# Transformer layer: sliding-window attention with bias and sinks, gated convolutional FFN

A Trainium2 kernel in Tile, and a series of changes to it. Each change is traced through the code, then its result is given.

The kernel runs one transformer layer over 512 tokens: normalised sliding-window attention with a relative bias and sinks, then a gated feed-forward network with a three-tap convolution. ScalarE and VectorE split most fp32 matmul operands into float32r high and low parts, and `prod` sums three TensorE products in one of eight PSUM bank tiles, whose tags have one slot each. The attention loop steps through `fillers()`, which yields after each `prod` of the query projections and then of the output sums `d0`; after each yield, `events` issues the key, score, transpose and value work of 32 units planned for that step. Matmuls and transposes keep program order on TensorE, while Tile's slots and tracked dependencies order everything else. Weights stream through two `raw` slots and eight slots each of `wh` and `wl`, and DRAM tiles hold the bias rows `ed`, the early attention outputs `od` and the residual `x2d`.

## The inputs

The reference program's inputs, by name, type and shape:

~~~text
x: float32 [1, 512, 2048]
rel_bias_table: float32 [32, 32]
hgrn_lb_logits: float32 [1, 2048]
norm_g: float32 [1, 4, 2048]
ffn_w_up: float32 [1, 2048, 11264]
ffn_conv: float32 [1, 3, 11264]
ffn_w_down: float32 [1, 5632, 2048]
swa_w_in: float32 [1, 2048, 3072]
swa_w_out: float32 [1, 2048, 2048]
swa_sinks: float32 [1, 32]
diff_w_in: float32 [0, 2048, 6144]
diff_w_out: float32 [0, 2048, 2048]
diff_lambda: float32 [0, 4, 64]
diff_subln_g: float32 [0, 128]
hgrn_w_in: float32 [0, 2048, 8192]
hgrn_w_out: float32 [0, 2048, 2048]
hgrn_norm_g: float32 [0, 128]
dsa_w_in: float32 [0, 2048, 4176]
dsa_w_out: float32 [0, 2048, 2048]
~~~

## The kernel

This version passes the check below.

~~~python
import math
from contextlib import ExitStack
import numpy as np
import concourse.bass as bass
import concourse.tile as tile
from concourse import mybir
from concourse._compat import with_exitstack
from concourse.masks import make_identity
F32 = mybir.dt.float32
F32R = mybir.dt.float32r
AF = mybir.ActivationFunctionType
ALU = mybir.AluOpType
PSUM = bass.MemoryType.PSUM
DRAM = bass.MemoryType.DRAM
P = 128
D = 2048
S = 512
NT = S // P
KT = D // P
DFF = 5632
NF = DFF // P
HD = 64
NH = 32
NKV = 8
WIN = 128
NBUCK = 32
EPS = 1e-6
MASKED = -1.0e30
QH = P // 2
WK = P + QH
BLEN = 2 * P
FC = 4
ND = D // 512
@with_exitstack
def trunk(ctx, tc, xT, x, gcol, grow, table, onehot, masked, sinks, conv,
          wkv, wq, wo, wup, wdn, out):
    nc = tc.nc
    pool = lambda name, bufs, **kw: tc.tile_pool(name=name, bufs=bufs, **kw)
    const = ctx.enter_context(pool("const", 1))
    wraw = ctx.enter_context(pool("wraw", 2))
    wsp = ctx.enter_context(pool("wsp", 8))
    ps = ctx.enter_context(pool("ps", 1, space=PSUM))
    dr = ctx.enter_context(pool("dr", 1, space=DRAM))
    acts = ctx.enter_context(ExitStack())
    act = acts.enter_context(pool("act", 1))
    def bank(i):
        return ps.tile([P, 512], F32, name=f"b{i}", bufs=1)
    ah = act.tile([P, NT, KT, P], F32R, name="ah")
    al = act.tile([P, NT, KT, P], F32R, name="al")
    def split(hi, lo, src):
        nc.scalar.activation(hi, src, AF.Copy)
        nc.vector.tensor_tensor(lo, src, hi.bitcast(F32), ALU.subtract)
    def weights(dram, u):
        raw = wraw.tile([P, 1024], F32, name="raw")
        nc.sync.dma_start(raw, dram[u])
        hi = wsp.tile([P, 1024], F32R, name="wh")
        lo = wsp.tile([P, 1024], F32R, name="wl")
        split(hi, lo, raw)
        return hi, lo
    def mm(o, l, r, start, stop):
        tc.keep_in_program_order(nc.tensor.matmul(o, l, r, start=start, stop=stop))
    def flip(o, src):
        tc.keep_in_program_order(nc.tensor.transpose(o, src, ident))
    def prod(o, lhs, rhs, start, stop):
        (lh, ll), (rh, rl) = lhs, rhs
        mm(o, lh, rh, start, False)
        mm(o, lh, rl, False, False)
        mm(o, ll, rh, False, stop)
    def cols(w, k):
        return tuple(t[:, k * P:(k + 1) * P] for t in w)
    def wide(w, k):
        return tuple(t[:, k * 512:(k + 1) * 512] for t in w)
    def moving(kt, t0=0, t1=NT):
        return ah[:, t0:t1, kt, :], al[:, t0:t1, kt, :]
    def station(b, kt):
        return ah[:, b, kt, :], al[:, b, kt, :]
    def project(o, dram, u0):
        o3 = o.rearrange("p (a b) -> p a b", a=NT)
        for u in range(2):
            w = weights(dram, u0 + u)
            for k in range(8):
                kt = u * 8 + k
                prod(o3, cols(w, k), moving(kt), kt == 0, kt == KT - 1)
                yield
    def rstd(r, ss, n, work):
        v = work.tile([P, 4], F32, name="rs")
        nc.vector.tensor_scalar(v[:, 0:1], ss, 1.0 / n, EPS, ALU.mult, ALU.add)
        nc.scalar.activation(v[:, 1:2], v[:, 0:1], AF.Sqrt)
        nc.vector.reciprocal(v[:, 2:3], v[:, 1:2])
        nc.vector.scalar_tensor_tensor(v[:, 3:4], v[:, 2:3], v[:, 0:1], v[:, 2:3], ALU.mult, ALU.mult)
        nc.vector.tensor_scalar(v[:, 3:4], v[:, 3:4], -0.5, 1.5, ALU.mult, ALU.add)
        nc.vector.tensor_tensor(r, v[:, 2:3], v[:, 3:4], ALU.mult)
    gc = const.tile([P, KT], F32, name="gc")
    nc.scalar.dma_start(gc, gcol)
    ident = const.tile([P, P], F32, name="ident")
    make_identity(nc, ident)
    sink = const.tile([P, NKV, 2], F32, name="sink")
    cw = const.tile([P, 2 * NF, 3], F32, name="cw")
    od = dr.tile([3, 2, P, NT, 512], F32, name="od")
    ed = dr.tile([NH, BLEN], F32, name="ed")
    rd = dr.tile([NT, P], F32, name="rd")
    with ExitStack() as att:
        one = att.enter_context(pool("one", 1))
        rc = one.tile([P, NT], F32, name="rc")
        rb = one.tile([P, S], F32, name="rb")
        vs = one.tile([P, NT, NKV, P], F32R, name="vs")
        kn = one.tile([P, 4, S], F32, name="kn")
        pts = [one.tile([P, 2, 2, 2 * P], F32, name=f"pt{i}") for i in range(2)]
        with ExitStack() as ph:
            pa = ph.enter_context(pool("pa", 3))
            def token_half(b, h, ss):
                r = pa.tile([P, 1024], F32, name="xr")
                nc.sync.dma_start(r, x[b * P:(b + 1) * P, h * 1024:(h + 1) * 1024])
                nc.scalar.activation(r, r, AF.Square, accum_out=ss[:, h:h + 1])
                if h == 1:
                    nc.vector.tensor_tensor(ss[:, 0:1], ss[:, 0:1], ss[:, 1:2], ALU.add)
                    rstd(rc[:, b:b + 1], ss[:, 0:1], D, pa)
            def x_slice(kt, src):
                src = src.rearrange("p (a b) -> p a b", a=NT)
                nc.scalar.activation(ah[:, :, kt, :], src, AF.Copy, scale=gc[:, kt:kt + 1])
                nc.vector.scalar_tensor_tensor(al[:, :, kt, :], src, gc[:, kt:kt + 1],
                                               ah[:, :, kt, :].bitcast(F32), ALU.mult, ALU.subtract)
            r = pa.tile([P, 1024], F32, name="xr")
            oh, mk, tb = r[:NBUCK, :BLEN], r[:NH, BLEN:2 * BLEN], r[:NBUCK, 2 * BLEN:2 * BLEN + NH]
            nc.scalar.dma_start(tb, table)
            nc.scalar.dma_start(oh, onehot)
            nc.scalar.dma_start(mk, masked)
            pe = bank(7)
            mm(pe[:NH, :BLEN], tb, oh, True, True)
            nc.vector.tensor_tensor(mk, pe[:NH, :BLEN], mk, ALU.add)
            nc.scalar.dma_start(ed, mk)
            pkv = [bank(i) for i in range(8)]
            ss = None
            for kt in range(KT):
                if kt == 0:
                    for h in range(2):
                        r = pa.tile([P, 512], F32, name="xs")
                        nc.sync.dma_start(r, xT[:, h * 512:(h + 1) * 512])
                        if h == 0:
                            w = weights(wkv, 0)
                        x_slice(h, r)
                elif kt % 2 == 0:
                    r = pa.tile([P, 1024], F32, name="xr")
                    nc.sync.dma_start(r, xT[:, kt * 512:(kt + 2) * 512])
                    for h in range(2):
                        x_slice(kt + h, r[:, h * 512:(h + 1) * 512])
                if kt:
                    w = weights(wkv, kt)
                if kt == 1:
                    for e in range(2):
                        nc.scalar.dma_start(sink[e * HD:(e + 1) * HD],
                                            sinks[e:e + 1].to_broadcast([HD, 2 * NKV]).rearrange("p (j g) -> p j g", g=2))
                    nc.scalar.dma_start(cw, conv)
                if 4 <= kt < 12:
                    if kt % 2 == 0:
                        ss = pa.tile([P, 2], F32, name="ss")
                    token_half((kt - 4) // 2, kt % 2, ss)
                if kt == 12:
                    nc.scalar.dma_start(rd.rearrange("b p -> p b"), rc)
                    nc.scalar.dma_start(rb, rd.rearrange("b p -> (b p)")[None, :].to_broadcast([P, S]))
                for i in range(4):
                    o3 = pkv[i].rearrange("p (a b) -> p a b", a=NT)
                    prod(o3, cols(w, i), moving(kt), kt == 0, kt == KT - 1)
                for b in range(NT):
                    prod(pkv[4 + b], station(b, kt), wide(w, 1), kt == 0, kt == KT - 1)
            for i in range(4):
                nc.vector.tensor_tensor(kn[:, i, :], pkv[i], rb, ALU.mult)
        kvp = att.enter_context(pool("kvp", 2))
        sp = att.enter_context(pool("sp", 3))
        two = att.enter_context(pool("two", 2))
        small = att.enter_context(pool("small", 4))
        nc.gpsimd.memset(pts[0], 0.0)
        nc.gpsimd.memset(pts[1], 0.0)
        for b in range(NT):
            vn = two.tile([P, 512], F32, name="qn")
            nc.vector.tensor_scalar_mul(vn, pkv[4 + b], rc[:, b:b + 1])
            v4 = vn.rearrange("p (j e d) -> p j e d", e=2, d=HD)
            t4 = vs[:, b].rearrange("p (j e) (s d) -> p j e s d", e=2, s=2)
            for e in range(2):
                nc.scalar.activation(t4[:, :, e, e, :], v4[:, :, e, :], AF.Copy)
                nc.vector.tensor_tensor(t4[:, :, e, 1 - e, :], v4[:, :, e, :],
                                        t4[:, :, e, e, :].bitcast(F32), ALU.subtract)
        xk = {}
        bias = {}
        def keys(j):
            i, e = divmod(j, 2)
            a, b = slice(e * HD, (e + 1) * HD), slice((1 - e) * HD, (2 - e) * HD)
            t = kvp.tile([P, 2, S], F32R, name="xk")
            src = kn[a, i, :]
            nc.scalar.activation(t[a, e, :], src, AF.Copy)
            nc.scalar.activation(t[b, 1 - e, :], src, AF.Copy)
            hi = t[a, e, :].bitcast(F32)
            nc.vector.tensor_tensor(t[b, e, :], src, hi, ALU.subtract)
            nc.vector.tensor_tensor(t[a, 1 - e, :], src, hi, ALU.subtract)
            xk[j] = t
            bias[j] = two.tile([P, 2, WK], F32, name="bias")
            for e in range(2):
                nc.scalar.dma_start(bias[j][e * HD:(e + 1) * HD],
                                    bass.AP(tensor=ed.tensor, offset=ed.offset + (4 * j + e) * BLEN,
                                            ap=[[1, HD], [2 * BLEN, 2], [1, WK]]))
        sq = {}
        def proj_q(t):
            pq = bank(t % 2)
            yield from project(pq, wq, 2 * t)
            qn = two.tile([P, S], F32, name="qn")
            nc.vector.scalar_tensor_tensor(qn, pq, HD ** -0.5, rb, ALU.mult, ALU.mult)
            s2 = sp.tile([P, 2 * NT, 2, QH], F32R, name="sq")
            for e in range(2):
                a, b = slice(e * HD, (e + 1) * HD), slice((1 - e) * HD, (2 - e) * HD)
                src = qn[a].rearrange("p (b q) -> p b q", q=QH)
                nc.scalar.activation(s2[a, :, e, :], src, AF.Copy)
                nc.vector.tensor_tensor(s2[b, :, e, :], src, s2[a, :, e, :].bitcast(F32), ALU.subtract)
            sq[t] = s2
        o32 = {}
        class Unit:
            def __init__(self, u):
                self.u = u
                self.j, self.n = divmod(u, NT)
                self.pt = pts[u % 2]
                self.th = {}
            def span(self, s):
                if self.n:
                    return QH * s, WK
                return P, QH * (s + 1)
            def scores(self, s):
                j, n = self.j, self.n
                if s == 0:
                    self.st = small.tile([P, 4, 4], F32, name="st")
                st, pt = self.st, self.pt
                k0, nk = self.span(s)
                pc = bank(2 + (2 * self.u + s) % 3).rearrange("p (g k) -> p g k", g=2)
                for g in range(2):
                    q = sq[2 * j + g][:, 2 * n + s].rearrange("p e q -> p (e q)")
                    for v in range(2):
                        key = xk[j][:, v, (n - 1) * P + k0:(n - 1) * P + k0 + nk]
                        mm(pc[:, g, :nk], q, key, v == 0, v == 1)
                for g in range(2):
                    m = 2 * s + g
                    nc.vector.tensor_tensor_reduce(pt[:, s, g, k0:k0 + nk], pc[:, g, :nk],
                                                   bias[j][:, g, :nk][:, ::-1], 1.0,
                                                   sink[:, j, g:g + 1], ALU.add, ALU.max, st[:, 0, m:m + 1])
                if s == 0:
                    return
                nc.vector.tensor_scalar_mul(st[:, 1, :], st[:, 0, :], -1.0)
                for m in range(4):
                    k0, nk = self.span(m // 2)
                    p = pt[:, m // 2, m % 2, k0:k0 + nk]
                    nc.scalar.activation(p, p, AF.Exp, bias=st[:, 1, m:m + 1], accum_out=st[:, 2, m:m + 1])
                d3 = st[:, 3, :].rearrange("p (s g) -> p s g", s=2)
                nc.vector.tensor_tensor(d3, sink[:, j, None, :].to_broadcast([P, 2, 2]),
                                        st[:, 0, :].rearrange("p (s g) -> p s g", s=2), ALU.subtract)
                nc.scalar.activation(st[:, 3, :], st[:, 3, :], AF.Exp)
                nc.vector.tensor_tensor(st[:, 2, :], st[:, 2, :], st[:, 3, :], ALU.add)
                nc.vector.reciprocal(st[:, 2, :], st[:, 2, :])
                for m in range(4):
                    k0, nk = self.span(m // 2)
                    p = pt[:, m // 2, m % 2, k0:k0 + nk]
                    nc.vector.tensor_scalar_mul(p, p, st[:, 2, m:m + 1])
            def turn(self, c):
                if c == 0 and self.n == 0:
                    return
                pp = bank(5 + c)
                for m in range(4):
                    flip(pp[:, m * P:(m + 1) * P], self.pt[:, m // 2, m % 2, c * P:(c + 1) * P])
                th = two.tile([P, 512], F32R, name="th")
                tl = two.tile([P, 512], F32R, name="tl")
                split(th, tl, pp)
                self.th[c] = th, tl
            def values(self, c):
                j, n = self.j, self.n
                if c == 0 and n == 0:
                    return
                if c == 0 or n == 0:
                    self.po = bank(7)
                v = vs[:, n - 1 + c, j, :]
                for k in range(2):
                    mm(self.po, v, self.th[c][k], k == 0 and (c == 0 or n == 0), c == 1 and k == 1)
                if c == 0:
                    return
                i, e = divmod(j, 2)
                if e == 0:
                    o32[n] = two.tile([P, 512], F32, name="o32", bufs=4)
                o, po = o32[n], self.po
                a, b = slice(e * HD, (e + 1) * HD), slice((1 - e) * HD, (2 - e) * HD)
                nc.scalar.activation(o[a], po[b], AF.Copy)
                nc.vector.tensor_tensor(o[a], po[a], o[a], ALU.add)
                if e == 0:
                    return
                if i == 3:
                    hi, lo = ah[:, n, 12:16, :], al[:, n, 12:16, :]
                else:
                    hi = two.tile([P, 4, P], F32R, name="oh", bufs=1)
                    lo = two.tile([P, 4, P], F32R, name="ol", bufs=1)
                src = o.rearrange("p (s g q) -> p s g q", s=2, q=QH)
                split(hi.rearrange("p g (s q) -> p s g q", s=2), lo.rearrange("p g (s q) -> p s g q", s=2), src)
                if i < 3:
                    for v, t in enumerate((hi, lo)):
                        nc.sync.dma_start(od[i, v, :, n, :], t.bitcast(F32).rearrange("p g q -> p (g q)"))
        def reload(i):
            for v, t in enumerate((ah, al)):
                nc.sync.dma_start(t[:, :, 4 * i:4 * i + 4, :].bitcast(F32),
                                  od[i, v].rearrange("p n (g q) -> p n g q", g=4))
        d0 = {}
        uo = {}
        def first_out():
            for i in range(3):
                reload(i)
            for toks, bs in (((0, 1), (0, 1)), ((2, 3), (3, 4))):
                for b, k in zip(toks, bs):
                    d0[b] = bank(k)
                for u in range(6):
                    if u not in uo:
                        uo[u] = weights(wo, u)
                    for b in toks:
                        for k in range(2):
                            prod(d0[b], station(b, 2 * u + k), wide(uo[u], k), u + k == 0, False)
                            yield
        def fillers():
            for t in range(2, 16):
                yield from proj_q(t)
            yield from first_out()
        events = {}
        for u in range(NKV * NT):
            t = Unit(u)
            if t.n == 0 and u:
                events.setdefault(8 * u - 8, []).append((keys, t.j))
            for off, f, a in ((0, t.scores, 0), (1, t.scores, 1), (11, t.turn, 0), (12, t.turn, 1),
                              (17, t.values, 0), (18, t.values, 1)):
                events.setdefault(8 * u + off, []).append((f, a))
        keys(0)
        for t in range(2):
            for _ in proj_q(t):
                pass
        at = 0
        for _ in fillers():
            for f, a in events.pop(at, ()):
                f(a)
            at += 1
        for k in sorted(events):
            for f, a in events[k]:
                f(a)
    x2d = dr.tile([NT, P, D], F32, name="x2d")
    acc = ctx.enter_context(pool("acc", 1, side="right"))
    y = acc.tile([P, NT, D], F32, name="y")
    with ExitStack() as op:
        gp = op.enter_context(pool("gp", 1))
        xs = op.enter_context(pool("xs", 2))
        small = op.enter_context(pool("small2", 4))
        g1 = gp.tile([P, D], F32, name="g1")
        g2 = gp.tile([P, D], F32, name="g2")
        nc.scalar.dma_start(g1, grow[0:1, :].to_broadcast([P, D]))
        nc.scalar.dma_start(g2, grow[1:2, :].to_broadcast([P, D]))
        ss = gp.tile([P, NT, 4], F32, name="ssm")
        def evac_m(b, d, o):
            c = slice(d * 512, (d + 1) * 512)
            junk = xs.tile([P, 512], F32, name="junk")
            nc.scalar.activation(junk, o, AF.Square, accum_out=ss[:, b, d:d + 1])
            nc.vector.tensor_tensor(y[:, b, c], o, g1[:, c], ALU.mult)
        def finish_tok(b):
            s1 = small.tile([P, 4], F32, name="s1")
            nc.vector.tensor_reduce(s1[:, 0:1], ss[:, b, :], mybir.AxisListType.X, ALU.add)
            rstd(s1[:, 1:2], s1[:, 0:1], D, small)
            xt = xs.tile([P, D], F32, name="xt")
            nc.sync.dma_start(xt, x[b * P:(b + 1) * P, :])
            s2 = small.tile([P, 4], F32, name="s2")
            for h in range(2):
                c = slice(h * 1024, (h + 1) * 1024)
                nc.vector.scalar_tensor_tensor(y[:, b, c], y[:, b, c], s1[:, 1:2], xt[:, c], ALU.mult, ALU.add)
                nc.scalar.activation(xt[:, c], y[:, b, c], AF.Square, accum_out=s2[:, h:h + 1])
            nc.scalar.dma_start(x2d[b], y[:, b, :])
            nc.vector.tensor_tensor(s2[:, 2:3], s2[:, 0:1], s2[:, 1:2], ALU.add)
            rstd(s2[:, 3:4], s2[:, 2:3], D, small)
            for h in range(4):
                c = slice(h * 512, (h + 1) * 512)
                nc.vector.scalar_tensor_tensor(xt[:, c], y[:, b, c], s2[:, 3:4], g2[:, c], ALU.mult, ALU.mult)
            return xt
        def turn_tok(b, xt):
            for h in range(4):
                pp = bank(3 + h % 2)
                for k in range(4):
                    flip(pp[:, k * P:(k + 1) * P], xt[:, (4 * h + k) * P:(4 * h + k + 1) * P])
                d = (slice(None), b, slice(4 * h, 4 * h + 4))
                split(ah[d].rearrange("p a b -> p (a b)"), al[d].rearrange("p a b -> p (a b)"), pp)
        def oproj(d, o, us):
            for u in us:
                w = weights(wo, 8 * d + u)
                for b in range(NT):
                    for k in range(2):
                        kt = 2 * u + k
                        prod(o[b], station(b, kt), wide(w, k), kt == 0, kt == KT - 1)
            for b in range(NT):
                evac_m(b, d, o[b])
        oproj(0, d0, (6, 7))
        oproj(1, [bank(k) for k in (2, 5, 6, 7)], range(8))
        oproj(2, [bank(k) for k in (0, 1, 3, 4)], range(8))
        ws = [weights(wo, 24 + u) for u in range(8)]
        xn = {}
        for b, bk in enumerate((2, 5, 6, 7)):
            o = bank(bk)
            for kt in range(KT):
                prod(o, station(b, kt), wide(ws[kt // 2], kt % 2), kt == 0, kt == KT - 1)
                if kt == 12 and b > 1:
                    turn_tok(b - 2, xn[b - 2])
            evac_m(b, 3, o)
            xn[b] = finish_tok(b)
        wu = {(h, u): weights(wup, 2 * h + u) for h in range(4) for u in range(2)}
        o = [bank(k) for k in (0, 1, 2, 5)]
        def up_part(t0, hs):
            for h in hs:
                o3 = o[h].rearrange("p (a b) -> p a b", a=NT)[:, t0:t0 + 2, :]
                for kt in range(KT):
                    prod(o3, cols(wu[h, kt // 8], kt % 8), moving(kt, t0, t0 + 2), kt == 0, kt == KT - 1)
        up_part(0, (0, 1))
        turn_tok(2, xn[2])
        up_part(0, (2, 3))
        turn_tok(3, xn[3])
        up_part(2, range(4))
    ffs = ctx.enter_context(ExitStack())
    hp = ffs.enter_context(pool("hp", 6, side="right"))
    cp = ffs.enter_context(pool("cp", 2, side="right"))
    hs = {}
    def conv_half(o, f, half):
        c = cp.tile([P, S], F32, name=f"c{half}")
        w = cw[:, half * NF + f, :]
        nc.scalar.activation(c, o, AF.Copy, scale=w[:, 2:3])
        nc.vector.scalar_tensor_tensor(c[:, 1:], o[:, :S - 1], w[:, 1:2], c[:, 1:], ALU.mult, ALU.add)
        nc.vector.scalar_tensor_tensor(c[:, 2:], o[:, :S - 2], w[:, 0:1], c[:, 2:], ALU.mult, ALU.add)
        return c
    def gate(f, o):
        cg = conv_half(o[0], f, 0)
        nc.scalar.activation(cg, cg, AF.Silu)
        cv = conv_half(o[1], f, 1)
        nc.vector.tensor_tensor(cv, cg, cv, ALU.mult)
        h = hp.tile([P, 2, S], F32R, name="h")
        split(h[:, 0, :], h[:, 1, :], cv)
        hs[f] = h
    def up(f):
        o = [bank(k) for k in ((0, 1), (2, 5))[f % 2]]
        for half in range(2):
            for _ in project(o[half], wup, 4 * f + 2 * half):
                pass
        gate(f, o)
    cnt = [0]
    def down_group(c, b, d, ws):
        o = bank((3, 4, 6, 7)[cnt[0] % 4])
        cnt[0] += 1
        for k in range(FC):
            h = hs[FC * c + k]
            lhs = tuple(h[:, v, b * P:(b + 1) * P] for v in range(2))
            prod(o, lhs, wide(ws[k // 2], k % 2), k == 0, k == FC - 1)
        cs = slice(d * 512, (d + 1) * 512)
        if c == 0:
            nc.scalar.activation(y[:, b, cs], o, AF.Copy)
        else:
            nc.vector.tensor_tensor(y[:, b, cs], o, y[:, b, cs], ALU.add)
    def wd(c, d):
        return [weights(wdn, (c * ND + d) * 2 + u) for u in range(2)]
    def down(c):
        for d in range(ND):
            ws = wd(c, d)
            for b in range(NT):
                down_group(c, b, d, ws)
    NC = NF // FC
    gate(0, o[0:2])
    gate(1, o[2:4])
    up(2)
    up(3)
    for c in range(1, NC):
        up(FC * c)
        down(c - 1)
        for k in range(1, FC):
            up(FC * c + k)
    acts.close()
    fin = ctx.enter_context(pool("fin", 1))
    small = ctx.enter_context(pool("small3", 4))
    g3 = fin.tile([P, D], F32, name="g3")
    nc.scalar.dma_start(g3, grow[2:3, :].to_broadcast([P, D]))
    x2 = [fin.tile([P, D], F32, name=f"x2_{b}") for b in range(NT)]
    for b in range(NT):
        nc.sync.dma_start(x2[b], x2d[b])
    ws = [wd(NC - 1, d) for d in range(ND)]
    for b in range(NT):
        s1 = small.tile([P, 8], F32, name="s1")
        for d in range(ND):
            cs = slice(d * 512, (d + 1) * 512)
            down_group(NC - 1, b, d, ws[d])
            junk = fin.tile([P, 512], F32, name="junk", bufs=2)
            nc.scalar.activation(junk, y[:, b, cs], AF.Square, accum_out=s1[:, d:d + 1])
            nc.vector.tensor_tensor(y[:, b, cs], y[:, b, cs], g3[:, cs], ALU.mult)
        nc.vector.tensor_reduce(s1[:, 4:5], s1[:, 0:4], mybir.AxisListType.X, ALU.add)
        rstd(s1[:, 5:6], s1[:, 4:5], D, small)
        for h in range(2):
            c = slice(h * 1024, (h + 1) * 1024)
            nc.vector.scalar_tensor_tensor(x2[b][:, c], y[:, b, c], s1[:, 5:6], x2[b][:, c], ALU.mult, ALU.add)
            nc.sync.dma_start(out[b * P:(b + 1) * P, c], x2[b][:, c])
def _bucket_constants():
    m = np.arange(BLEN)
    dist = m - (QH - 1)
    n = np.maximum(dist, 0)
    exact = NBUCK // 2
    ratio = np.log(np.maximum(n, 1).astype(np.float32) / exact) / math.log(128 / exact)
    large = np.minimum(exact + (ratio * (NBUCK - exact)).astype(np.int32), NBUCK - 1)
    bucket = np.where(n < exact, n, large)
    live = (dist >= 0) & (dist < WIN)
    onehot = ((bucket[None, :] == np.arange(NBUCK)[:, None]) & live[None, :]).astype(np.float32)
    masked = np.broadcast_to(np.where(live, 0.0, MASKED).astype(np.float32), (NH, BLEN))
    return onehot, np.ascontiguousarray(masked)
def _stationary(w):
    k, n = w.shape
    return np.ascontiguousarray(w.reshape(2, 8, P, n // P, P).transpose(3, 0, 2, 1, 4)).reshape(n // P * 2, P, 1024)
def _moving(w, group):
    k, n = w.shape
    t = w.reshape(k // (group * P), group // 2, 2, P, n // 512, 512).transpose(0, 4, 1, 3, 2, 5)
    return np.ascontiguousarray(t).reshape(-1, P, 1024)
def _layout(x, rel_bias_table, norm_g, ffn_w_up, ffn_conv, ffn_w_down, swa_w_in, swa_w_out, swa_sinks):
    x = x[0]
    win = swa_w_in[0]
    up = ffn_w_up[0].reshape(D, 2, NF, P).transpose(0, 2, 1, 3).reshape(D, 2 * DFF)
    wo = swa_w_out[0].reshape(4, 2, 4, HD, D).transpose(0, 2, 1, 3, 4).reshape(D, D)
    onehot, masked = _bucket_constants()
    return {
        "xT": np.ascontiguousarray(x.T.reshape(KT, P, S).transpose(1, 0, 2)).reshape(P, KT * S),
        "x": np.ascontiguousarray(x),
        "gcol": np.ascontiguousarray(norm_g[0, 0].reshape(KT, P).T),
        "grow": np.ascontiguousarray(norm_g[0, 1:4]),
        "table": np.ascontiguousarray(rel_bias_table),
        "onehot": onehot,
        "masked": masked,
        "sinks": np.ascontiguousarray(swa_sinks[0].reshape(NH // 2, 2).T),
        "conv": np.ascontiguousarray(ffn_conv[0].reshape(3, 2 * NF, P).transpose(2, 1, 0)),
        "wkv": np.ascontiguousarray(win[:, D:].reshape(KT, P, 1024)),
        "wq": _stationary(win[:, :D]),
        "wo": _moving(wo, KT),
        "wup": _stationary(up),
        "wdn": _moving(ffn_w_down[0], FC),
    }
def kernel(x, rel_bias_table, hgrn_lb_logits, norm_g, ffn_w_up, ffn_conv, ffn_w_down,
           swa_w_in, swa_w_out, swa_sinks, diff_w_in, diff_w_out, diff_lambda, diff_subln_g,
           hgrn_w_in, hgrn_w_out, hgrn_norm_g, dsa_w_in, dsa_w_out):
    import concourse.bacc as bacc
    from concourse.bass_utils import run_bass_kernel_spmd
    arrays = _layout(*(np.asarray(a) for a in (x, rel_bias_table, norm_g, ffn_w_up, ffn_conv, ffn_w_down,
                                                swa_w_in, swa_w_out, swa_sinks)))
    nc = bacc.Bacc("TRN2", target_bir_lowering=False, num_devices=1, dynamic_dma_scratch_size=1024)
    args = [nc.dram_tensor(f"in_{n}", a.shape, mybir.dt.from_np(a.dtype), kind="ExternalInput").ap()
            for n, a in arrays.items()]
    args.append(nc.dram_tensor("out_0", (S, D), F32, kind="ExternalOutput").ap())
    with tile.TileContext(nc) as tc:
        trunk(tc, *args)
    r = run_bass_kernel_spmd(nc, [{f"in_{n}": a for n, a in arrays.items()}], core_ids=[0])
    return r.results[0]["out_0"].reshape(1, S, D)
~~~

## The check

Each version is built for the chip and then run in the instruction-level simulator with its race detector on. The run must end, and the outputs must be finite and agree with the reference within bounds. A version can fail by a data race (a PSUM bank conflict among them), a semaphore race, a deadlock, NaN or inf, wrong values, a read of memory that it has not written, or a refusal by the build. The simulator fills memory that was never written with NaN and refuses most reads of bytes that still belong to an earlier tile. Tile gives a tile its slot at its first write; tiles of one tag take their slots in the order in which the code first writes them, while other ready work may be reordered; a deadlock over slots is found when the kernel is built.

## Change 1, to the kernel above

~~~diff
--- before.py
+++ after.py
@@ -323,10 +323,10 @@
         for u in range(NKV * NT):
             t = Unit(u)
             if t.n == 0 and u:
-                events.setdefault(8 * u - 8, []).append((keys, t.j))
+                events.setdefault(8 * u - 4, []).append((keys, t.j))
             for off, f, a in ((0, t.scores, 0), (1, t.scores, 1), (11, t.turn, 0), (12, t.turn, 1),
                               (17, t.values, 0), (18, t.values, 1)):
-                events.setdefault(8 * u + off, []).append((f, a))
+                events.setdefault(8 * u + 7 + off, []).append((f, a))
         keys(0)
         for t in range(2):
             for _ in proj_q(t):
~~~

The change moves every unit's `scores`, `turn` and `values` events seven filler steps later and every `keys` event four steps later. Two things are to be checked: whether `sq[2j]` can give up its slot to `sq[2j+3]` without waiting on work held behind that write, and whether the last units' `pc` tiles get banks 3 and 4 before `d0[2]` and `d0[3]` are first written there.

`sp` has three slots, so `sq[2j+3]` takes the slot of `sq[2j]`, last read by `scores(1)` of unit 4j+3, now at step 32j+32. The write of `sq[2j+3]` is traced just before that step's `prod`. That `prod` uses bank 0, weights and `ah`; `values(0)` of unit 4j+1, at the same step, reads `vs` and `th`; the score matmuls read `xk[j]`, `sq[2j]` and `sq[2j+1]`. None needs `sq[2j+3]`, so the slot frees.

`proj_q(2)` to `proj_q(15)` give 14 × 16 = 224 steps and the first half of `first_out` 24. Step 248 therefore opens with the `prod` that first writes `d0[2]` in bank 3, and its events follow. One is `scores(1)` of unit 30 (8 × 30 + 7 + 1), whose `pc` is bank 2 + 61 % 3 = 3. It waits for `d0[2]`.

`d0[2]` frees after `oproj(0, d0, (6, 7))`, which reads `ah[:, 2, 12:16, :]`, written by unit 30's `values(1)` from the `pt` that this `pc` fills. The circle closes. TensorE stops there; six `uo` pairs plus `wo` 6 and 7 fill the eight `wh` slots, then both `raw` slots fill. Unit 31 wants bank 4 at step 255, after `d0[3]` at 250, but its matmul sits behind the blocked one.

Verdict: it deadlocks.

Result: the version deadlocked.

~~~text
DeadlockException: Deadlock detected!
Tile raw_3958 (needed by I-3959, InstDMACopy from kernel.py::55) is waiting for a slot of tag 'raw' (without tag= or offset=, a tile's tag is its name) of pool 'wraw' (bufs=2); all of that tag's slots are held by raw_3898, raw_3928.
Tile wh_3900 (needed by I-3902, InstActivation from kernel.py::51) is waiting for a slot of tag 'wh' (without tag= or offset=, a tile's tag is its name) of pool 'wsp' (bufs=8); all of that tag's slots are held by wh_3329, wh_3393, wh_3419, wh_3483, wh_3509, wh_3564, wh_3824, wh_3854.
Tile b3_3593 (needed by I-3594, InstMatmult from kernel.py::61) is waiting for a slot of tag 'b3' (without tag= or offset=, a tile's tag is its name) of pool 'ps' (bufs=1); all of that tag's slots are held by b3_3588.
[cut]
~~~

## Change 2, to the kernel above

~~~diff
--- before.py
+++ after.py
@@ -225,17 +225,18 @@
             def scores(self, s):
                 j, n = self.j, self.n
                 if s == 0:
+                    if n == 0:
+                        keys(j)
                     self.st = small.tile([P, 4, 4], F32, name="st")
                 st, pt = self.st, self.pt
                 k0, nk = self.span(s)
                 pc = bank(2 + (2 * self.u + s) % 3).rearrange("p (g k) -> p g k", g=2)
                 for g in range(2):
+                    m = 2 * s + g
                     q = sq[2 * j + g][:, 2 * n + s].rearrange("p e q -> p (e q)")
                     for v in range(2):
                         key = xk[j][:, v, (n - 1) * P + k0:(n - 1) * P + k0 + nk]
                         mm(pc[:, g, :nk], q, key, v == 0, v == 1)
-                for g in range(2):
-                    m = 2 * s + g
                     nc.vector.tensor_tensor_reduce(pt[:, s, g, k0:k0 + nk], pc[:, g, :nk],
                                                    bias[j][:, g, :nk][:, ::-1], 1.0,
                                                    sink[:, j, g:g + 1], ALU.add, ALU.max, st[:, 0, m:m + 1])
@@ -322,12 +323,9 @@
         events = {}
         for u in range(NKV * NT):
             t = Unit(u)
-            if t.n == 0 and u:
-                events.setdefault(8 * u - 8, []).append((keys, t.j))
-            for off, f, a in ((0, t.scores, 0), (1, t.scores, 1), (11, t.turn, 0), (12, t.turn, 1),
-                              (17, t.values, 0), (18, t.values, 1)):
+            for off, f, a in ((0, t.scores, 0), (1, t.scores, 1), (12, t.turn, 0), (13, t.turn, 1),
+                              (15, t.values, 0), (16, t.values, 1)):
                 events.setdefault(8 * u + off, []).append((f, a))
-        keys(0)
         for t in range(2):
             for _ in proj_q(t):
                 pass
~~~

The change calls `keys(j)` inside the first `scores` of each group, reduces each `g` right after its own matmuls, and moves the `turn` and `values` events. Two things are to be checked: whether the `g == 0` half of `pc` keeps its finished sums through the `g == 1` matmul with `start` set, and whether `turn` of a unit has read `pts[u % 2]` before unit `u + 2` rewrites it.

`pc` is one bank viewed as two halves of 256 columns. The `g == 0` matmuls fill columns 0 to at most 191 and finish with `v == 1`. The `g == 1` matmul with `start` then writes from column 256. The Trainium skill's page "PSUM — Partial Sum Buffer" states that such a matmul clears the bank's written bits and leaves the data. No further `g == 0` matmul accumulates on the cleared bits, so the sums stay. Tile serialises accesses by two engines to one bank of a tile, so the `g == 1` matmul also waits for the `g == 0` `tensor_tensor_reduce`.

`turn` of unit u runs at steps 8u+12 and 8u+13; `scores` of unit u+2 starts at 8u+16. Its reduces into `pts[u % 2]` are traced after the flips, and Tile holds those writes for these reads. `values` follows at 8u+15 and 8u+16, before the next `turn` at 8u+20 asks for the two `th` slots.

`keys(j)` stands at the top of `scores(0)`, before `xk[j]` and `bias[j]` are read. Of the two `kvp` slots it takes that of `xk[j-2]`, last read at step 32j−39.

Verdict: it passes the check.

Result: the version passed the check.

## Change 3, to the kernel above

~~~diff
--- before.py
+++ after.py
@@ -146,7 +146,9 @@
                         x_slice(kt + h, r[:, h * 512:(h + 1) * 512])
                 if kt:
                     w = weights(wkv, kt)
-                if kt == 1:
+                if kt == 3:
+                    for t, src in ((tb, table), (oh, onehot), (mk, masked)):
+                        nc.scalar.dma_start(t, src)
                     for e in range(2):
                         nc.scalar.dma_start(sink[e * HD:(e + 1) * HD],
                                             sinks[e:e + 1].to_broadcast([HD, 2 * NKV]).rearrange("p (j g) -> p j g", g=2))
@@ -191,7 +193,7 @@
             nc.scalar.activation(t[b, 1 - e, :], src, AF.Copy)
             hi = t[a, e, :].bitcast(F32)
             nc.vector.tensor_tensor(t[b, e, :], src, hi, ALU.subtract)
-            nc.vector.tensor_tensor(t[a, 1 - e, :], src, hi, ALU.subtract)
+            nc.scalar.activation(t[a, 1 - e, :], t[b, e, :].bitcast(F32), AF.Copy)
             xk[j] = t
             bias[j] = two.tile([P, 2, WK], F32, name="bias")
             for e in range(2):
@@ -228,7 +230,7 @@
                     self.st = small.tile([P, 4, 4], F32, name="st")
                 st, pt = self.st, self.pt
                 k0, nk = self.span(s)
-                pc = bank(2 + (2 * self.u + s) % 3).rearrange("p (g k) -> p g k", g=2)
+                pc = bank(2 if self.u == 31 else 2 + (2 * self.u + s + 1) % 3).rearrange("p (g k) -> p g k", g=2)
                 for g in range(2):
                     q = sq[2 * j + g][:, 2 * n + s].rearrange("p e q -> p (e q)")
                     for v in range(2):
~~~

The change loads `tb`, `oh` and `mk` again at `kt == 3` along with `sink` and `cw`, derives the second low key copy from the first, and renumbers the `pc` banks. Two things are to be checked: whether the first `xr` tile still owns its slot when those loads write it, and whether every `pc` tile in banks 3 and 4 is first written before `d0[2]` and `d0[3]`.

`pa` gives tag `xr` three slots. Its tiles are, in order, the setup tile `r`, the load at `kt == 2`, the load at `kt == 4` and the `token_half` tile at `kt == 4`; `kt == 0` uses tag `xs`. The fourth tile is the first that can take the slot of `r`. The loads at `kt == 3` come before it and are accessors of `r`, whose release depends on all of them, so `r` owns its slot when they write. Tile also holds them behind the `mm` that reads `tb` and `oh` and the DMA from `mk`, so `ed` receives the summed rows.

The second low key copy reads `t[b, e, :]` after VectorE writes it, a tracked dependency. It carries the same `src - hi`, already in float32r.

`d0[2]` is first written in bank 3 at step 14 × 16 + 24 = 248 and `d0[3]` in bank 4 at 250. Unit 30 uses bank 2 + 61 % 3 = 3 at step 240 and bank 2 + 62 % 3 = 4 at 241. Unit 31 uses bank 2 at 248 and 249, its second tile waiting for the first one's matmuls and reduces, which are traced before it. Each `pc` tile in banks 3 and 4 comes first.

Verdict: it passes the check.

Result: the version passed the check.

## Change 4, to the kernel above

~~~diff
--- before.py
+++ after.py
@@ -120,15 +120,6 @@
                 nc.scalar.activation(ah[:, :, kt, :], src, AF.Copy, scale=gc[:, kt:kt + 1])
                 nc.vector.scalar_tensor_tensor(al[:, :, kt, :], src, gc[:, kt:kt + 1],
                                                ah[:, :, kt, :].bitcast(F32), ALU.mult, ALU.subtract)
-            r = pa.tile([P, 1024], F32, name="xr")
-            oh, mk, tb = r[:NBUCK, :BLEN], r[:NH, BLEN:2 * BLEN], r[:NBUCK, 2 * BLEN:2 * BLEN + NH]
-            nc.scalar.dma_start(tb, table)
-            nc.scalar.dma_start(oh, onehot)
-            nc.scalar.dma_start(mk, masked)
-            pe = bank(7)
-            mm(pe[:NH, :BLEN], tb, oh, True, True)
-            nc.vector.tensor_tensor(mk, pe[:NH, :BLEN], mk, ALU.add)
-            nc.scalar.dma_start(ed, mk)
             pkv = [bank(i) for i in range(8)]
             ss = None
             for kt in range(KT):
@@ -137,7 +128,12 @@
                         r = pa.tile([P, 512], F32, name="xs")
                         nc.sync.dma_start(r, xT[:, h * 512:(h + 1) * 512])
                         if h == 0:
-                            w = weights(wkv, 0)
+                            nc.scalar.dma_start(gc, gcol)
+                            w = [wsp.tile([P, 1024], F32R, name=n) for n in ("wh", "wl")]
+                            raw = wraw.tile([P, 1024], F32, name="raw")
+                            for c in (slice(0, 512), slice(512, 1024)):
+                                nc.sync.dma_start(raw[:, c], wkv[0, :, c])
+                                split(w[0][:, c], w[1][:, c], raw[:, c])
                         x_slice(h, r)
                 elif kt % 2 == 0:
                     r = pa.tile([P, 1024], F32, name="xr")
@@ -228,7 +224,7 @@
                     self.st = small.tile([P, 4, 4], F32, name="st")
                 st, pt = self.st, self.pt
                 k0, nk = self.span(s)
-                pc = bank(2 + (2 * self.u + s) % 3).rearrange("p (g k) -> p g k", g=2)
+                pc = bank(2 if self.u == 31 else 2 + (2 * self.u + s + 1) % 3).rearrange("p (g k) -> p g k", g=2)
                 for g in range(2):
                     q = sq[2 * j + g][:, 2 * n + s].rearrange("p e q -> p (e q)")
                     for v in range(2):
@@ -320,13 +316,18 @@
                 yield from proj_q(t)
             yield from first_out()
         events = {}
+        def plan(at, f, *a):
+            events.setdefault(at, []).append((f, a))
         for u in range(NKV * NT):
             t = Unit(u)
+            at = 32 * t.j + 6 + (8 if t.j < NKV - 1 else 6) * t.n
             if t.n == 0 and u:
-                events.setdefault(8 * u - 8, []).append((keys, t.j))
-            for off, f, a in ((0, t.scores, 0), (1, t.scores, 1), (11, t.turn, 0), (12, t.turn, 1),
-                              (17, t.values, 0), (18, t.values, 1)):
-                events.setdefault(8 * u + off, []).append((f, a))
+                plan(at - 10, keys, t.j)
+            plan(at, t.scores, 0)
+            plan(at + (3 if u == 31 else 1), t.scores, 1)
+            for c in range(2):
+                plan(at + 11 + c, t.turn, c)
+                plan(at + 17 + c, t.values, c)
         keys(0)
         for t in range(2):
             for _ in proj_q(t):
@@ -334,11 +335,11 @@
         at = 0
         for _ in fillers():
             for f, a in events.pop(at, ()):
-                f(a)
+                f(*a)
             at += 1
         for k in sorted(events):
             for f, a in events[k]:
-                f(a)
+                f(*a)
     x2d = dr.tile([NT, P, D], F32, name="x2d")
     acc = ctx.enter_context(pool("acc", 1, side="right"))
     y = acc.tile([P, NT, D], F32, name="y")
@@ -381,8 +382,8 @@
                     flip(pp[:, k * P:(k + 1) * P], xt[:, (4 * h + k) * P:(4 * h + k + 1) * P])
                 d = (slice(None), b, slice(4 * h, 4 * h + 4))
                 split(ah[d].rearrange("p a b -> p (a b)"), al[d].rearrange("p a b -> p (a b)"), pp)
-        def oproj(d, o, us):
-            for u in us:
+        def oproj(d, o):
+            for u in range(8):
                 w = weights(wo, 8 * d + u)
                 for b in range(NT):
                     for k in range(2):
@@ -390,9 +391,13 @@
                         prod(o[b], station(b, kt), wide(w, k), kt == 0, kt == KT - 1)
             for b in range(NT):
                 evac_m(b, d, o[b])
-        oproj(0, d0, (6, 7))
-        oproj(1, [bank(k) for k in (2, 5, 6, 7)], range(8))
-        oproj(2, [bank(k) for k in (0, 1, 3, 4)], range(8))
+        w = [weights(wo, u) for u in (6, 7)]
+        for b in range(NT):
+            for k in range(4):
+                prod(d0[b], station(b, 12 + k), wide(w[k // 2], k % 2), False, k == 3)
+            evac_m(b, 0, d0[b])
+        oproj(1, [bank(k) for k in (2, 5, 6, 7)])
+        oproj(2, [bank(k) for k in (0, 1, 3, 4)])
         ws = [weights(wo, 24 + u) for u in range(8)]
         xn = {}
         for b, bk in enumerate((2, 5, 6, 7)):
~~~

The change drops the block that computes `mk` and stores it, reloads `gc`, splits the first `wkv` weights by halves, replans the unit events and banks, and finishes `d0` token by token. Two things are to be checked: whether the `pc` tiles of the last units precede `d0[2]` and `d0[3]` in banks 3 and 4, and whether `ed` holds the bias rows when `keys` reads it.

The query fillers take 14 × 16 = 224 steps and the first half of `first_out` 24. `d0[2]` is first written in bank 3 at step 248 and `d0[3]` in bank 4 at 250. In the last group `at` is 230 + 6n, so unit 30 has its scores at 242 and 243, in banks 2 + 61 % 3 = 3 and 2 + 62 % 3 = 4. Unit 31 uses bank 2 at 248 and 251. The last `pc` tiles of banks 3 and 4 precede `d0`, and this place holds.

`ed` is a DRAM tile of `[NH, BLEN]`. The deleted block formed the bias rows in `mk` and ended with `nc.scalar.dma_start(ed, mk)`. After the diff, `ed` appears at its allocation and as the source of the `bias[j]` loads in `keys`.

`keys(0)` runs before the fillers. Its first load takes rows through `ap=[[1, HD], [2 * BLEN, 2], [1, WK]]`, that is 64 × 2 × 192 elements, all from bytes never written. The simulator fills such memory with NaN, so the whole transfer is NaN. On a chip, too, nothing would have put the bias rows there.

Verdict: it produces NaN or inf.

Result: the version produced NaN or inf.

~~~text
NonfiniteError: ed_84 has 24576 nan elements, 100%
~~~

## Change 5, to the kernel above

~~~diff
--- before.py
+++ after.py
@@ -228,7 +228,7 @@
                     self.st = small.tile([P, 4, 4], F32, name="st")
                 st, pt = self.st, self.pt
                 k0, nk = self.span(s)
-                pc = bank(2 + (2 * self.u + s) % 3).rearrange("p (g k) -> p g k", g=2)
+                pc = bank(2 if self.u == 31 else 2 + (2 * self.u + s + 1) % 3).rearrange("p (g k) -> p g k", g=2)
                 for g in range(2):
                     q = sq[2 * j + g][:, 2 * n + s].rearrange("p e q -> p (e q)")
                     for v in range(2):
@@ -320,13 +320,18 @@
                 yield from proj_q(t)
             yield from first_out()
         events = {}
+        def plan(at, f, *a):
+            events.setdefault(at, []).append((f, a))
         for u in range(NKV * NT):
             t = Unit(u)
+            at = 32 * t.j + 6 + (8 if t.j < NKV - 1 else 6) * t.n
             if t.n == 0 and u:
-                events.setdefault(8 * u - 8, []).append((keys, t.j))
-            for off, f, a in ((0, t.scores, 0), (1, t.scores, 1), (11, t.turn, 0), (12, t.turn, 1),
-                              (17, t.values, 0), (18, t.values, 1)):
-                events.setdefault(8 * u + off, []).append((f, a))
+                plan(at - 10, keys, t.j)
+            plan(at, t.scores, 0)
+            plan(at + (3 if u == 31 else 1), t.scores, 1)
+            for c in range(2):
+                plan(at + 11 + c, t.turn, c)
+                plan(at + 17 + c, t.values, c)
         keys(0)
         for t in range(2):
             for _ in proj_q(t):
@@ -334,11 +339,11 @@
         at = 0
         for _ in fillers():
             for f, a in events.pop(at, ()):
-                f(a)
+                f(*a)
             at += 1
         for k in sorted(events):
             for f, a in events[k]:
-                f(a)
+                f(*a)
     x2d = dr.tile([NT, P, D], F32, name="x2d")
     acc = ctx.enter_context(pool("acc", 1, side="right"))
     y = acc.tile([P, NT, D], F32, name="y")
@@ -381,8 +386,8 @@
                     flip(pp[:, k * P:(k + 1) * P], xt[:, (4 * h + k) * P:(4 * h + k + 1) * P])
                 d = (slice(None), b, slice(4 * h, 4 * h + 4))
                 split(ah[d].rearrange("p a b -> p (a b)"), al[d].rearrange("p a b -> p (a b)"), pp)
-        def oproj(d, o, us):
-            for u in us:
+        def oproj(d, o):
+            for u in range(8):
                 w = weights(wo, 8 * d + u)
                 for b in range(NT):
                     for k in range(2):
@@ -390,9 +395,13 @@
                         prod(o[b], station(b, kt), wide(w, k), kt == 0, kt == KT - 1)
             for b in range(NT):
                 evac_m(b, d, o[b])
-        oproj(0, d0, (6, 7))
-        oproj(1, [bank(k) for k in (2, 5, 6, 7)], range(8))
-        oproj(2, [bank(k) for k in (0, 1, 3, 4)], range(8))
+        w = [weights(wo, u) for u in (6, 7)]
+        for b in range(NT):
+            for k in range(4):
+                prod(d0[b], station(b, 12 + k), wide(w[k // 2], k % 2), False, k == 3)
+            evac_m(b, 0, d0[b])
+        oproj(1, [bank(k) for k in (2, 5, 6, 7)])
+        oproj(2, [bank(k) for k in (0, 1, 3, 4)])
         ws = [weights(wo, 24 + u) for u in range(8)]
         xn = {}
         for b, bk in enumerate((2, 5, 6, 7)):
~~~

The change replans the unit events with a tighter spacing in the last group, renumbers the `pc` banks with unit 31 wholly in bank 2, and finishes `d0` token by token. Two things are to be checked: whether the `pc` tiles in banks 3 and 4 are first written before `d0[2]` and `d0[3]`, and whether `turn` has read `pts[u % 2]` before unit `u + 2` overwrites it.

`d0[2]` is first written in bank 3 at step 14 × 16 + 24 = 248 and `d0[3]` in bank 4 at 250. With `at = 230 + 6n` in the last group, unit 30 scores at 242 and 243, in banks 2 + 61 % 3 = 3 and 2 + 62 % 3 = 4. Unit 31 keeps to bank 2 at 248 and 251. The last `pc` tiles in banks 3 and 4 come before `d0`, and their release depends on their own matmuls and reduces, all traced before step 248.

`turn(1)` of unit u runs at `at + 12`. With a spacing of 8, unit u+2 starts at `at + 16`. With 6 it starts at `at + 12`, the same step: unit 28 meets unit 30 at 242, and unit 29 meets unit 31 at 248. `plan` appends in the order of u, so the flips are traced before the reduces that rewrite `pts[u % 2]`, and Tile holds those writes for the flips. The same order puts `values(c)` before the next unit's `turn(c)`, which reuses a `th` slot.

Finishing `d0` adds tiles 12 to 15 with `start` False onto sums begun at `u + k == 0`; each bank holds one sum. The six `uo` pairs and two `w` pairs fill exactly eight `wh` slots.

Verdict: it passes the check.

Result: the version passed the check.
